# A change to a kernel

A Trainium2 kernel in Tile for eight cores. Each change is traced through the code before it is run; then its result is given, and at the end why.

## The inputs

From the reference program:

~~~python
D_MODEL = 1024
BATCH = 1
SEQ = 2048
DEPTH = 1
N_MIXERS = 4
N_HEADS = 16
HEAD_DIM = D_MODEL // N_HEADS
D_FF = ((8 * D_MODEL // 3 + 127) // 128) * 128
SHORT_CONV_K = 3
CONFORMER_K = 31
FFN_CONV_K = 3
FOX_Q_BLOCK = 128
MOBA_BLOCK = 256
MOBA_TOPK = 3
MOBA_Q_CHUNK = 64
ALIBI_MAX_EXP = 8.0
RMS_EPS = 1e-6
LN_EPS = 1e-5
NEG_INF = -1e30
kernel_name = 'hybrid_interleaved_conv_fox_moba_block'
_drawn_inputs = setup_float32
def setup_float32(seed: int = 0) -> dict:
    key = jax.random.key(0)
    ks = iter(jax.random.split(key, 40))
    f32 = jnp.float32
    D = D_MODEL
    def w(shape, fan_in, mult=1.0):
        return jax.random.normal(next(ks), shape, f32) * (mult * fan_in ** -0.5)
    def gain(shape):
        return 1.0 + 0.02 * jax.random.normal(next(ks), shape, f32)
    def bias(shape):
        return 0.02 * jax.random.normal(next(ks), shape, f32)
    n_a, n_b, n_c, n_d = [len(range(m, DEPTH, N_MIXERS)) for m in range(N_MIXERS)]
    return {
        'x': jax.random.normal(next(ks), (BATCH, SEQ, D), f32),
        'c': jax.random.normal(next(ks), (BATCH, D), f32),
        'ln_mix_g': gain((DEPTH, D)),
        'ln_ffn_g': gain((DEPTH, D)),
        'ada_w': w((DEPTH, D, 6 * D), D, 0.5),
        'ada_b': bias((DEPTH, 6 * D)),
        'ffn_up': w((DEPTH, D, 2 * D_FF), D),
        'ffn_conv': w((DEPTH, FFN_CONV_K, D_FF), FFN_CONV_K),
        'ffn_down': w((DEPTH, D_FF, D), D_FF),
        'sc_in': w((n_a, D, 3 * D), D),
        'sc_conv': w((n_a, SHORT_CONV_K, D), SHORT_CONV_K),
        'sc_out': w((n_a, D, D), D),
        'cf_in': w((n_b, D, 2 * D), D),
        'cf_dw': w((n_b, CONFORMER_K, D), CONFORMER_K),
        'cf_dw_b': bias((n_b, D)),
        'cf_ln_g': gain((n_b, D)),
        'cf_ln_b': bias((n_b, D)),
        'cf_out': w((n_b, D, D), D),
        'fox_in': w((n_c, D, 3 * D + N_HEADS), D),
        'fox_bf': jax.random.uniform(next(ks), (n_c, N_HEADS), f32, 1.0, 4.0),
        'fox_qn': gain((n_c, HEAD_DIM)),
        'fox_kn': gain((n_c, HEAD_DIM)),
        'fox_out': w((n_c, D, D), D),
        'moba_in': w((n_d, D, 3 * D), D),
        'moba_qn': gain((n_d, HEAD_DIM)),
        'moba_kn': gain((n_d, HEAD_DIM)),
        'moba_out': w((n_d, D, D), D),
    }
def setup_float32(seed=0):
    import zlib
    import numpy as np
    out = dict(_drawn_inputs(seed))
    spreads = {}
    factors = {'ln_mix_g': 4.511, 'ln_ffn_g': 39.138}
    for name, (base, spread) in spreads.items():
        noise = np.random.default_rng([zlib.crc32(name.encode()), seed]).standard_normal(out[name].shape)
        drawn = base * np.exp(spread * noise) if base else spread * noise
        out[name] = jnp.asarray(drawn.astype(out[name].dtype))
    for name, factor in factors.items():
        out[name] = (out[name] * factor).astype(out[name].dtype)
    return out
def setup_inputs():
    return {k: jnp.asarray(v).astype(jnp.bfloat16) for k, v in setup_float32(0).items()}
~~~

## The kernel

This version passes the check below.

~~~python
import concourse.bass as bass
import concourse.tile as tile
from concourse import mybir
from concourse.libnrt import PhysicalAddress
from concourse.masks import make_identity
from concourse.replica_groups import get_dma_mask_from_physical, logical_to_physical_core_id
BF = mybir.dt.bfloat16
F32 = mybir.dt.float32
ACT = mybir.ActivationFunctionType
ALU = mybir.AluOpType
D = 1024
DFF = 2816
NJ = DFF // 128
RMS_EPS = 1e-6
GROUPS = [list(range(8))]
PIECES = ((0, 0, 512), (0, 512, 512), (1, 0, 256), (1, 256, 256), (1, 512, 256), (1, 768, 128), (1, 896, 128))
def input_shard_spec():
    return {}
def kernel(tc, ins, outs):
    nc = tc.nc
    x = ins["x"][0]
    out = outs[0][0]
    with (
        tc.sbuf_pool(name="cst", bufs=1) as cst,
        tc.sbuf_pool(name="wk", bufs=1) as wk,
        tc.sbuf_pool(name="tmp", bufs=3) as tmp,
        tc.sbuf_pool(name="wpool", bufs=1) as wp,
        tc.psum_pool(name="psum", bufs=8) as pp,
        tc.manual_schedule(engines={mybir.EngineType.PE, mybir.EngineType.SP}),
    ):
        def psum(dt=F32):
            return pp.tile([128, 512 if dt == F32 else 1024], dt, name="ps", tag="ps")
        def after(load, inst):
            tc.add_manual_dep(
                load.ins, inst.ins.name,
                mybir.DependencyInfo(mybir.DependencyClass.Sync, mybir.DependencyReason.DATA),
                reason="leave the DMA engines to the exchange",
            )
        def to_all(cc, sem, dst, src):
            for arm in tc.SwitchCoreId([mybir.EngineType.Pool], n=128):
                rank = arm.logical % 8
                me = logical_to_physical_core_id(arm.logical)
                peers = [logical_to_physical_core_id(arm.logical - rank + r) for r in range(8)]
                masks = [get_dma_mask_from_physical(me, p) if p != me else 0xFFFF for p in peers]
                free, engines = set(range(16)), {}
                for p, m in sorted(zip(peers, masks), key=lambda pm: bin(pm[1]).count("1")):
                    pick = sorted(e for e in free if m >> e & 1)[:2]
                    free -= set(pick)
                    engines[p] = sum(1 << e for e in pick)
                send = []
                for p in peers:
                    to = PhysicalAddress.from_phys(p)
                    send.append(
                        bass.RemoteDMATransfer(
                            dma_engine_mask=engines[p], src=src,
                            dst=bass.Dst(dst(rank), rid=to.rid, pnc=to.pnc, write_sem=sem.sem),
                        )
                    )
                cc.remote_dma_fused(send)
        c_sb = cst.tile([128, 8], BF, name="c_sb")
        ada1 = cst.tile([128, 8, 256], BF, name="ada1")
        xin = [wk.tile([128, D], BF, name=f"x{t}", tag="e2k", bufs=6) for t in range(2)]
        xh = wk.tile([32, 128], BF, name="xh")
        rows = cst.tile([98, 128], BF, name="rows")
        b1 = cst.tile([2, 128], BF, name="b1")
        b2 = cst.tile([4, 128], BF, name="b2")
        lnm = cst.tile([8, 128], BF, name="lnm")
        ada_w = ins["ada_w"][0].rearrange("(p j) n -> p j n", j=8)
        sc_in = ins["sc_in"][0].rearrange("(k p) n -> p k n", p=128)
        off = {"b": 0, "c": D, "x": 2 * D}
        win = {}
        def load_in(typ, half, q=None, ks=(0, 8)):
            if (typ, half) not in win:
                win[typ, half] = wp.tile([128, 8, 512], BF, name="wbig", tag="wbig", bufs=6)
            o, n = (0, 512) if q is None else (q * 256, 256)
            c0 = off[typ] + half * 512 + o
            k0, k1 = ks
            return nc.sync.dma_start(
                out=win[typ, half][:, k0:k1, o : o + n], in_=sc_in[:, k0:k1, c0 : c0 + n]
            )
        for arm in tc.SwitchCoreId([mybir.EngineType.SP], n=128):
            rank = arm.logical % 8
            r0, c0 = rank * 256, rank * 256
            nc.sync.dma_start(out=ada1[:, 0:6], in_=ada_w[:, 0:6, c0 : c0 + 256])
            nc.sync.dma_start(out=c_sb[:], in_=ins["c"][0].rearrange("(p j) -> p j", j=8))
            nc.sync.dma_start(out=ada1[:, 6:8], in_=ada_w[:, 6:8, c0 : c0 + 256])
            nc.sync.dma_start(out=b1[:], in_=ins["ada_b"][0][c0 : c0 + 256].rearrange("(r c) -> r c", c=128))
            h0 = (r0 + 2044) % 2048
            nc.sync.dma_start(out=xh[:], in_=x[h0 : h0 + 4, :].rearrange("t (k p) -> (t k) p", p=128))
            nc.sync.dma_start(out=xin[1][:], in_=x[r0 + 128 : r0 + 256, :])
            nc.sync.dma_start(out=xin[0][:, 0:576], in_=x[r0 : r0 + 128, 0:576])
            nc.sync.dma_start(out=xin[0][:, 576:1024], in_=x[r0 : r0 + 128, 576:1024])
            nc.sync.dma_start(out=lnm[:], in_=ins["ln_mix_g"][0].rearrange("(k p) -> k p", p=128))
            load_in("c", 0, 0, (0, 4))
        pid = nc.vector.partition_id()
        nc.sync.dma_start(out=rows[0:24], in_=ins["sc_conv"][0].rearrange("t (k p) -> (t k) p", p=128))
        nc.sync.dma_start(out=rows[24:32], in_=ins["ln_ffn_g"][0].rearrange("(k p) -> k p", p=128))
        nc.sync.dma_start(out=rows[32:98], in_=ins["ffn_conv"][0].rearrange("t (k p) -> (t k) p", p=128))
        m1 = cst.tile([16, 128], F32, name="m1")
        m2 = cst.tile([32, 128], BF, name="m2")
        xT = wk.tile([128, 8, 272], BF, name="xT")[:, :, 12:272]
        hT = wk.tile([128, 8, 272], BF, name="hT")[:, :, 12:272]
        with tc.collective(replica_groups=GROUPS, shared_outs=[m1[:], m2[:]], sems=2) as cc:
            with tc.manual_schedule(
                engines={mybir.EngineType.DVE, mybir.EngineType.Activation, mybir.EngineType.Pool}
            ):
                warm = cst.tile([128, 256], BF, name="warm")
                nc.vector.memset(warm[:], 0.0)
                ident = cst.tile([128, 128], BF, name="ident")
                make_identity(nc, ident[:])
                identf = cst.tile([128, 128], F32, name="identf")
                ones = cst.tile([128, 128], BF, name="ones")
                nc.vector.memset(ones[:], 1.0 / D)
                mhalf = cst.tile([128, 4], F32, name="mhalf")
                nc.vector.memset(mhalf[:], -0.5)
                maskt = cst.tile([128, 8], F32, name="maskt")
                nc.vector.memset(maskt[:], 1.0)
                nc.vector.memset(maskt[:, 0:1], 0.0)
                mask = cst.tile([128, 1], F32, name="mask")
                nc.vector.tensor_copy(identf[:], ident[:])
                nc.vector.tensor_copy(mask[:], maskt[:, bass.ds(pid, 1)])
                cs = cst.tile([128, 8], BF, name="cs")
                nc.scalar.activation(cs[:], warm[:, 0:8], ACT.Silu)
                nc.scalar.activation(cs[:], c_sb[:], ACT.Silu)
                ps_w, misc = psum(), psum()
                ps_n = [psum() for _ in range(4)]
                def keep_warm(n, cols=256):
                    for _ in range(n):
                        nc.tensor.matmul(
                            ps_w[:, 0:cols], lhsT=warm[:, 0:128], rhs=warm[:, 0:cols], start=True, stop=True
                        )
                def squares(t, n):
                    junk = tmp.tile([128, 768], BF, name="junk", tag="f4")
                    junk2 = tmp.tile([128, 512], BF, name="junk2", tag="ta")
                    ma = wk.tile([128, 1], F32, name=f"ma{t}")
                    mb = wk.tile([128, 1], F32, name=f"mb{t}")
                    nc.scalar.activation(junk[:, 0:n], xin[t][:, 0:n], ACT.Square, scale=1.0 / 32.0, accum_out=ma[:])
                    nc.vector.scalar_tensor_tensor(
                        junk2[:, 0 : 1024 - n], xin[t][:, n:1024], 1.0 / D, xin[t][:, n:1024], ALU.mult, ALU.mult,
                        accum_out=mb[:],
                    )
                    return ma, mb
                def inv_rms(ma, mb, name):
                    ms = wk.tile([128, 1], F32, name=f"ms_{name}")
                    nc.gpsimd.tensor_scalar(ms[:], ma[:], mb[:], RMS_EPS, ALU.add, ALU.add)
                    r = wk.tile([128, 1], F32, name=f"r_{name}")
                    nc.gpsimd.tensor_tensor(r[:], ms[:], mhalf[:, 0:1], ALU.pow)
                    return r
                def diag(r):
                    n = r.shape[0]
                    dg = wk.tile([n, n], BF, name=f"dg_{r.name}")
                    nc.vector.tensor_scalar(dg[:], ident[0:n, 0:n], r[:], None, ALU.mult)
                    return dg
                def raw(t, ps):
                    for k in range(8):
                        nc.tensor.transpose(
                            ps[:, k * 128 : k * 128 + 128], xin[t][:, k * 128 : (k + 1) * 128], ident[:]
                        )
                def raw_out(t, ps):
                    nc.scalar.activation(
                        xT[:, :, 4 + t * 128 : 132 + t * 128], ps[:].rearrange("p (k t) -> p k t", k=8), ACT.Copy
                    )
                def normed(t, dg):
                    for k in (0, 2, 4, 6, 1, 3, 5, 7):
                        nc.tensor.matmul(
                            ps_n[2 * t + k % 2][:, (k // 2) * 128 : (k // 2) * 128 + 128],
                            lhsT=xin[t][:, k * 128 : (k + 1) * 128], rhs=dg[:], start=True, stop=True,
                        )
                def halo(c0, rhs):
                    nc.tensor.matmul(misc[:, c0 : c0 + 32], lhsT=xh[:], rhs=rhs, start=True, stop=True)
                    return misc[:, c0 : c0 + 32].rearrange("p (t k) -> p k t", k=8)
                four = wk.tile([32, 4], F32, name="four")
                nc.vector.tensor_reduce(
                    four[:], identf[0:32, 0:32].rearrange("p (t k) -> p t k", k=8), mybir.AxisListType.X, ALU.add
                )
                same = wk.tile([32, 32], F32, name="same")
                nc.vector.tensor_copy(
                    same[:].rearrange("p (t k) -> p t k", k=8), four[:].unsqueeze(2).to_broadcast([32, 4, 8])
                )
                keep_warm(15)
                ps_x = [psum(BF), psum(BF)]
                for h in range(2):
                    for j in range(8):
                        nc.tensor.matmul(
                            ps_n[3][:, h : h + 1], lhsT=ada1[:, j, h * 128 : h * 128 + 128], rhs=cs[:, j : j + 1],
                            start=j == 0, stop=j == 7,
                        )
                m1c = cst.tile([128, 2], BF, name="m1c")
                sqh = wk.tile([32, 1], F32, name="sqh")
                junkh = wk.tile([32, 128], BF, name="junkh")
                nc.vector.scalar_tensor_tensor(junkh[:], xh[:], 1.0 / D, xh[:], ALU.mult, ALU.mult, accum_out=sqh[:])
                nc.vector.tensor_copy(m1c[:], ps_n[3][:, 0:2])
                keep_warm(2, 128)
                nc.tensor.matmul(ps_n[1][0:32, 0:1], lhsT=same[:], rhs=sqh[:], start=True, stop=True)
                nc.tensor.matmul(ps_n[2][0:2, 0:128], lhsT=m1c[:], rhs=ident[:], start=True, stop=True)
                msh = wk.tile([32, 1], F32, name="msh")
                nc.vector.tensor_scalar(msh[:], ps_n[1][0:32, 0:1], RMS_EPS, None, ALU.add)
                m1s = cst.tile([2, 128], F32, name="m1s")
                m1_ready = nc.vector.tensor_tensor(m1s[:], ps_n[2][0:2, 0:128], b1[:], ALU.add)
                rh = wk.tile([32, 1], F32, name="rh")
                nc.gpsimd.tensor_tensor(rh[:], msh[:], mhalf[0:32, 0:1], ALU.pow)
                to_all(cc, cc.sems[0], lambda r: m1[2 * r : 2 * r + 2, :], m1s[:])
                cc.wait_inc(cc.sems[0], 16, acquire=[m1[:]])
                raw(1, ps_x[1])
                sq1 = squares(1, 768)
                xhT = halo(0, ident[0:32, 0:32])
                r1 = inv_rms(*sq1, "1")
                sq0 = squares(0, 576)
                r0 = inv_rms(*sq0, "0")
                raw(0, ps_x[0])
                nc.tensor.matmul(ps_w[:, 16:24], lhsT=lnm[:], rhs=ident[0:8, 0:8], start=True, stop=True)
                nc.tensor.transpose(ps_w[:, 0:16], m1[:], identf[0:16, 0:16])
                nc.scalar.activation(xT[:, :, 0:4], xhT, ACT.Copy)
                gm = cst.tile([128, 8], F32, name="gm")
                nc.vector.tensor_copy(gm[:], ps_w[:, 16:24])
                dg1 = diag(r1)
                normed(1, dg1)
                gs1 = cst.tile([128, 8], F32, name="gs1")
                sh1 = cst.tile([128, 8], F32, name="sh1")
                nc.vector.scalar_tensor_tensor(gs1[:], ps_w[:, 8:16], 1.0, gm[:], ALU.add, ALU.mult)
                nc.vector.tensor_copy(sh1[:], ps_w[:, 0:8])
                def modulated(t, k):
                    src = ps_n[2 * t + k % 2][:, (k // 2) * 128 : (k // 2) * 128 + 128]
                    dst = hT[:, k, 4 + t * 128 : 132 + t * 128]
                    if k % 2 == 0:
                        nc.vector.tensor_scalar(dst, src, gs1[:, k : k + 1], sh1[:, k : k + 1], ALU.mult, ALU.add)
                    else:
                        nc.scalar.activation(
                            dst, src, ACT.Identity, bias=sh1[:, k : k + 1], scale=gs1[:, k : k + 1]
                        )
                for k in range(4):
                    modulated(1, k)
                dg0, dgh = diag(r0), diag(rh)
                for k in range(4, 8):
                    modulated(1, k)
            after(load_in("c", 0, 0, (4, 8)), m1_ready)
            load_in("x", 0, 0)
            pid_sp = nc.sync.partition_id()
            nc.sync.dma_start(
                out=b2[:],
                in_=ins["ada_b"][0][bass.ds(pid_sp * 512 + 2048, 512)].rearrange("(r c) -> r c", c=128),
            )
            load_in("c", 0, 1)
            load_in("x", 0, 1)
            ada2 = wp.tile([128, 8, 512], BF, name="ada2", tag="L8", bufs=4, padded_shape=[128, 8, 528])
            for q in range(2):
                load_in("c", 1, q)
                load_in("x", 1, q)
            nc.sync.dma_start(
                out=ada2[:],
                in_=ada_w[:, :, bass.ds(pid_sp * 512 + 2048, 512)],
            )
            load_in("b", 0)
            load_in("b", 1)
            up = ins["ffn_up"][0].rearrange("(k p) n -> p k n", p=128)
            down = ins["ffn_down"][0].rearrange("(k p) n -> p k n", p=128)
            wu = {}
            wd = []
            def load_ffn(qs):
                for q in qs:
                    for typ, o in (("u", 0), ("g", DFF)):
                        w = wp.tile([128, 8, 256], BF, name="wup", tag="wup", bufs=11)
                        nc.sync.dma_start(out=w[:], in_=up[:, :, o + q * 256 : o + q * 256 + 256])
                        wu[typ, q] = w
                    for i in {4: (0,), 5: (1,), 6: (2,), 9: (3,), 10: (4, 5)}.get(q, ()):
                        n = min(4, NJ - 4 * i)
                        w = wp.tile([128, 4, D], BF, name="wbig", tag="wbig", bufs=6)
                        nc.sync.dma_start(out=w[:, :n], in_=down[:, 4 * i : 4 * i + n, :])
                        wd.append(w)
            def mm_in(ps, typ, j, k, a=0, b=260):
                nc.tensor.matmul(
                    ps[:, 0 : b - a], lhsT=win[typ, j // 4][:, k, (j % 4) * 128 : (j % 4) * 128 + 128],
                    rhs=hT[:, k, a:b], start=k == 0, stop=k == 7,
                )
            cv = wp.tile([128, 8, 264], F32, name="cv", tag="L8", bufs=4)[:, :, 0:258]
            def conv_mix(j, pc, px):
                cx = tmp.tile([128, 260], BF, name="cx")
                nc.scalar.activation(cx[:], pc[:, 0:260], ACT.Copy)
                p = tmp.tile([128, 260], F32, name="p", tag="ta")
                nc.vector.tensor_tensor(p[:], px[:, 0:260], cx[:], ALU.mult)
                t1 = tmp.tile([128, 258], F32, name="t1", tag="tb")
                nc.scalar.activation(t1[:], p[:, 2:260], ACT.Copy, scale=cols[:, 16 + j : 17 + j])
                t2 = tmp.tile([128, 258], F32, name="t2", tag="tc")
                nc.vector.scalar_tensor_tensor(t2[:], p[:, 1:259], cols[:, 8 + j : 9 + j], t1[:], ALU.mult, ALU.add)
                nc.vector.scalar_tensor_tensor(cv[:, j, :], p[:, 0:258], cols[:, j : j + 1], t2[:], ALU.mult, ALU.add)
            cols = cst.tile([128, 98], F32, name="cols")
            grp = {(typ, j): psum() for typ in ("c", "x") for j in (0, 1)}
            def first_c(ks, a, b):
                for k in ks:
                    for j in (0, 1):
                        nc.tensor.matmul(
                            grp["c", j][:, a:b], lhsT=win["c", 0][:, k, j * 128 : j * 128 + 128], rhs=hT[:, k, a:b],
                            start=k == 0, stop=k == 7,
                        )
            first_c(range(4), 132, 260)
            with tc.manual_schedule(engines={mybir.EngineType.DVE, mybir.EngineType.Activation}):
                normed(0, dg0)
                xnh = halo(32, dgh[:])
                for k in range(2):
                    modulated(0, k)
                hh = wk.tile([128, 8, 4], F32, name="hh")
                nc.vector.scalar_tensor_tensor(
                    hh[:], xnh, mask[:], gs1[:].unsqueeze(2).to_broadcast([128, 8, 4]), ALU.mult, ALU.mult
                )
                nc.vector.scalar_tensor_tensor(
                    hT[:, :, 0:4], sh1[:].unsqueeze(2).to_broadcast([128, 8, 4]), mask[:], hh[:], ALU.mult, ALU.add
                )
                for k in range(2, 8):
                    modulated(0, k)
                for t in range(2):
                    raw_out(t, ps_x[t])
                ones1 = cst.tile([128, 128], F32, name="ones1")
                nc.vector.memset(ones1[:], 1.0)
            first_c(range(4, 8), 132, 260)
            first_c(range(8), 0, 132)
            for k in range(8):
                for j in (0, 1):
                    mm_in(grp["x", j], "x", j, k)
            ps_r = psum()
            nc.tensor.matmul(ps_r[:, 0:98], lhsT=rows[:], rhs=ident[0:98, 0:98], start=True, stop=True)
            nc.vector.tensor_copy(cols[:], ps_r[:, 0:98])
            for j in (0, 1):
                conv_mix(j, grp["c", j], grp["x", j])
            for j in range(2, 8):
                pc, px = psum(), psum()
                for k in range(8):
                    mm_in(pc, "c", j, k)
                if j == 6:
                    ps_m2 = psum()
                    for b in range(4):
                        for i in range(8):
                            nc.tensor.matmul(
                                ps_m2[:, b : b + 1], lhsT=ada2[:, i, b * 128 : b * 128 + 128], rhs=cs[:, i : i + 1],
                                start=i == 0, stop=i == 7,
                            )
                    m2c = cst.tile([128, 4], BF, name="m2c")
                    nc.vector.tensor_copy(m2c[:], ps_m2[:, 0:4])
                for k in range(8):
                    mm_in(px, "x", j, k)
                conv_mix(j, pc, px)
                if j == 7:
                    ps_t2 = psum(BF)
                    nc.tensor.transpose(ps_t2[0:4, 0:128], m2c[:], ident[:])
                    m2s = cst.tile([4, 128], BF, name="m2s")
                    m2_ready = nc.vector.tensor_tensor(m2s[:], ps_t2[0:4, 0:128], b2[:], ALU.add)
                    to_all(cc, cc.sems[1], lambda r: m2[4 * r : 4 * r + 4, :], m2s[:])
                    cc.wait_inc(cc.sems[1], 16, acquire=[m2[:]])
                    wout = []
                    sc_out = ins["sc_out"][0].rearrange("(k p) n -> p k n", p=128)
                    for half in range(2):
                        w = wp.tile([128, 8, 512], BF, name=f"wout{half}", tag="L8", bufs=4)
                        for o in (0, 256):
                            c0 = half * 512 + o
                            ld = nc.sync.dma_start(out=w[:, :, o : o + 256], in_=sc_out[:, :, c0 : c0 + 256])
                            if c0 == 0:
                                after(ld, m2_ready)
                        wout.append(w)
                    load_ffn(range(8))
        gat = wk.tile([128, 8, 272], BF, name="gat")[:, :, 14:272]
        spans = ((0, 130), (130, 258))
        def b_block(h, j):
            a, b = spans[h]
            pb = psum()
            for k in range(8):
                mm_in(pb, "b", j, k, a + 2, b + 2)
            nc.vector.tensor_tensor(gat[:, j, a:b], pb[:, 0 : b - a], cv[:, j, a:b], ALU.mult)
        for j in range(8):
            b_block(0, j)
        for j in range(2):
            b_block(1, j)
        ps_c2 = psum(BF)
        nc.tensor.transpose(ps_c2[:, 0:32], m2[:], ident[0:32, 0:32])
        mod2 = cst.tile([128, 32], F32, name="mod2")
        nc.vector.tensor_copy(mod2[:], ps_c2[:, 0:32])
        gs2 = cst.tile([128, 8], F32, name="gs2")
        nc.vector.scalar_tensor_tensor(gs2[:], mod2[:, 16:24], 1.0, cols[:, 24:32], ALU.add, ALU.mult)
        sh2 = mod2[:, 8:16]
        row2 = nc.dram_tensor("row2", [8, 128], BF)
        nc.gpsimd.dma_start(out=row2[:], in_=m2[24:32, :])
        gt2 = wk.tile([128, D], BF, name="gt2", tag="e2k", bufs=6)
        nc.gpsimd.dma_start(out=gt2[:], in_=row2[:].rearrange("r c -> (r c)").unsqueeze(0).to_broadcast([128, D]))
        gt1 = mod2[:, 0:8]
        x1T = wk.tile([128, 8, 272], BF, name="x1T")[:, :, 14:272]
        h2T = wk.tile([128, 8, 272], BF, name="h2T")[:, :, 14:272]
        def out_proj(h, j):
            a, b = spans[h]
            py = psum()
            for k in range(8):
                nc.tensor.matmul(
                    py[:, 0 : b - a], lhsT=wout[j // 4][:, k, (j % 4) * 128 : (j % 4) * 128 + 128],
                    rhs=gat[:, k, a:b], start=k == 0, stop=k == 7,
                )
            nc.vector.scalar_tensor_tensor(
                x1T[:, j, a:b], py[:, 0 : b - a], gt1[:, j : j + 1], xT[:, j, 2 + a : 2 + b], ALU.mult, ALU.add
            )
            sq = tmp.tile([128, 130], BF, name="sq", bufs=10)
            nc.scalar.activation(sq[:, 0 : b - a], x1T[:, j, a:b], ACT.Square)
            return sq
        sh2m = cst.tile([128, 8], F32, name="sh2m")
        nc.vector.tensor_scalar(sh2m[:], sh2, mask[:], None, ALU.mult)
        def ssq(h, sqs):
            s0 = 2 if h == 0 else 0
            ps = psum()
            for j in range(8):
                nc.tensor.matmul(ps[:, 0:1], lhsT=sqs[j][:, s0 : s0 + 128], rhs=ones[:, 0:1], start=j == 0, stop=j == 7)
            for j in range(8 if h == 0 else 0):
                nc.tensor.matmul(ps[:, 1:3], lhsT=ones[:], rhs=sqs[j][:, 0:2], start=j == 0, stop=j == 7)
            n = 3 if h == 0 else 1
            ms = wk.tile([128, 4], F32, name=f"n_ms{h}")
            r = wk.tile([128, 4], F32, name=f"n_r{h}")
            nc.vector.tensor_scalar(ms[:, :n], ps[:, :n], RMS_EPS, None, ALU.add)
            nc.gpsimd.tensor_tensor(r[:, 0:1], ms[:, 0:1], mhalf[:, 0:1], ALU.pow)
            diag = wk.tile([128, 128], F32, name=f"diag{h}")
            nc.vector.tensor_scalar(diag[:], identf[:], r[:, 0:1], None, ALU.mult)
            if h == 0:
                rb = wk.tile([128, 2], F32, name="rb")
                nc.gpsimd.tensor_tensor(rb[:], ms[:, 1:3], mhalf[:, 0:2], ALU.pow)
                return diag, rb
            return diag
        def spread(diag, h):
            ps = psum()
            nc.tensor.matmul(ps[:, 0:128], lhsT=ones1[:], rhs=diag[:], start=True, stop=True)
            bs = wk.tile([128, 128], F32, name=f"bs{h}")
            nc.scalar.activation(bs[:], ps[:, 0:128], ACT.Copy)
            return ps, bs
        def before(r):
            u = wk.tile([128, 8, 2], F32, name="u")
            nc.vector.tensor_tensor(
                u[:], x1T[:, :, 0:2], r[:].unsqueeze(1).to_broadcast([128, 8, 2]), ALU.mult
            )
            v = wk.tile([128, 8, 2], F32, name="v")
            nc.vector.scalar_tensor_tensor(
                v[:], u[:], mask[:], gs2[:].unsqueeze(2).to_broadcast([128, 8, 2]), ALU.mult, ALU.mult
            )
            nc.vector.tensor_tensor(
                h2T[:, :, 0:2], v[:], sh2m[:].unsqueeze(2).to_broadcast([128, 8, 2]), ALU.add
            )
        def modulate(h, k, bc):
            a, b = (2, 130) if h == 0 else spans[1]
            t = tmp.tile([128, 128], F32, name="hn", bufs=4)
            if k in ((5, 7) if h == 0 else (1, 3, 5, 7)):
                nc.gpsimd.tensor_tensor(t[:], x1T[:, k, a:b], bc[1][:], ALU.mult)
                if h == 0:
                    nc.scalar.activation(
                        h2T[:, k, a:b], t[:], ACT.Identity, bias=sh2[:, k : k + 1], scale=gs2[:, k : k + 1]
                    )
                else:
                    nc.gpsimd.tensor_scalar(
                        h2T[:, k, a:b], t[:], gs2[:, k : k + 1], sh2[:, k : k + 1], ALU.mult, ALU.add
                    )
            else:
                nc.vector.scalar_tensor_tensor(
                    t[:], x1T[:, k, a:b], gs2[:, k : k + 1], bc[0][:, 0:128], ALU.mult, ALU.mult
                )
                nc.scalar.activation(h2T[:, k, a:b], t[:], ACT.Identity, bias=sh2[:, k : k + 1])
        res = wk.tile([128, 2, D], BF, name="res")
        def x1_nat(k):
            nc.sync.dma_start_transpose(out=res[:, :, k * 128 : k * 128 + 128], in_=x1T[:, k, 2:258])
        act = [wk.tile([128, 256], BF, name=f"act{j}") for j in range(NJ)]
        def mm_u(pu, j, k, a, n):
            q, o = j // 2, (j % 2) * 128
            nc.tensor.matmul(
                pu[:, 0 : n + 2], lhsT=wu["u", q][:, k, o : o + 128], rhs=h2T[:, k, a : a + n + 2],
                start=k == 0, stop=k == 7,
            )
        def mm_g(pg, j, k, a, n):
            q, o = j // 2, (j % 2) * 128
            nc.tensor.matmul(
                pg[:, 0:n], lhsT=wu["g", q][:, k, o : o + 128], rhs=h2T[:, k, a + 2 : a + n + 2],
                start=k == 0, stop=k == 7,
            )
        def glu(j, a, n, pu, pg):
            w = [cols[:, 32 + 22 * i + j : 33 + 22 * i + j] for i in range(3)]
            t1 = tmp.tile([128, 256], F32, name="f1", tag="ta")
            nc.scalar.activation(t1[:, :n], pu[:, 2 : n + 2], ACT.Copy, scale=w[2])
            t2 = tmp.tile([128, 256], F32, name="f2", tag="tb")
            nc.vector.scalar_tensor_tensor(t2[:, :n], pu[:, 1 : n + 1], w[1], t1[:, :n], ALU.mult, ALU.add)
            t3 = tmp.tile([128, 256], F32, name="f3", tag="tc")
            nc.vector.scalar_tensor_tensor(t3[:, :n], pu[:, 0:n], w[0], t2[:, :n], ALU.mult, ALU.add)
            s = tmp.tile([128, 256], F32, name="f4", tag="f4")
            nc.scalar.activation(s[:, :n], t3[:, :n], ACT.Silu)
            nc.vector.tensor_tensor(act[j][:, a : a + n], pg[:, 0:n], s[:, :n], ALU.mult)
        def ffn(j, a, n):
            pu, pg = psum(), psum()
            for k in range(8):
                mm_u(pu, j, k, a, n)
            for k in range(8):
                mm_g(pg, j, k, a, n)
            glu(j, a, n, pu, pg)
        def ffn_pair(j0, a, n, aside=None):
            ps = [(psum(), psum()) for _ in range(2)]
            for k in range(8):
                if aside and k == 6:
                    aside()
                for i in range(2):
                    mm_u(ps[i][0], j0 + i, k, a, n)
                    mm_g(ps[i][1], j0 + i, k, a, n)
            for i in range(2):
                glu(j0 + i, a, n, *ps[i])
        SPLIT = 8
        sqa = [out_proj(0, j) for j in range(8)]
        for j in range(2, 4):
            b_block(1, j)
        diag_a, rb = ssq(0, sqa)
        for j in range(4, 8):
            b_block(1, j)
        bc_a = spread(diag_a, 0)
        before(rb)
        sqb = []
        for j in range(8):
            sqb.append(out_proj(1, j))
            modulate(0, j, bc_a)
        half_b = []
        def ssq_b():
            with tc.high_priority():
                half_b.append(ssq(1, sqb))
        for k in range(8):
            x1_nat(k)
        load_ffn(range(8, NJ // 2))
        ffn_pair(0, 0, 128, ssq_b)
        ffn(2, 0, 128)
        with tc.high_priority():
            bc_b = spread(half_b[0], 1)
        for j in range(3, SPLIT):
            ffn(j, 0, 128)
            for k in {3: (1, 3, 5, 7, 0, 2), 4: (4, 6)}.get(j, ()):
                modulate(1, k, bc_b)
        for j in range(2):
            ffn(j, 128, 128)
        for j in range(2, SPLIT):
            ffn(j, 128, 128)
        for j in range(SPLIT, NJ):
            ffn(j, 0, 256)
        land = [wp.tile([128, 7 * 512], BF, name=f"land{b}", tag="L8", bufs=4) for b in range(4)]
        nc.vector.tensor_copy(land[0][:, 0:1], act[18][:, 255:256])
        with tc.collective(replica_groups=GROUPS, shared_outs=[b[:] for b in land], sems=len(PIECES)) as cc:
            last = PIECES[-1]
            tail = [wp.tile([128, 16, 128], BF, name="wup", tag="wup", bufs=11) for _ in range(2)]
            for i, w in enumerate(wd):
                n = min(4, NJ - 4 * i)
                nc.gpsimd.tensor_tensor(
                    tail[i // 4][:, (i % 4) * 4 : (i % 4) * 4 + n, :], w[:, 0:n, 896:1024],
                    gt2[:, 896:1024].unsqueeze(1).to_broadcast([128, n, 128]), ALU.mult,
                )
            for t, c0, n in PIECES:
                ps = psum()
                if (t, c0, n) == last:
                    nc.tensor.matmul(ps[:, :n], lhsT=x1T[:, 7, 130:258], rhs=ident[:], start=True, stop=False)
                    for j in range(NJ):
                        nc.tensor.matmul(
                            ps[:, :n], lhsT=act[j][:, 128:256], rhs=tail[j // 16][:, j % 16, :],
                            start=False, stop=j == NJ - 1,
                        )
                    nc.vector.tensor_copy(res[:, t, c0 : c0 + n], ps[:, :n])
                    continue
                for j in range(NJ):
                    nc.tensor.matmul(
                        ps[:, :n], lhsT=act[j][:, t * 128 : t * 128 + 128],
                        rhs=wd[j // 4][:, j % 4, c0 : c0 + n], start=j == 0, stop=j == NJ - 1,
                    )
                for i in range(0, n, 256):
                    m, c = min(n, 256), c0 + i
                    o = tmp.tile([128, 256], F32, name="o", tag="ta")
                    nc.vector.tensor_tensor(
                        o[:, :m], ps[:, i : i + m], gt2[:, c : c + m], ALU.mult
                    )
                    nc.vector.tensor_tensor(res[:, t, c : c + m], o[:, :m], res[:, t, c : c + m], ALU.add)
            def landing(i):
                t, c0, n = PIECES[i]
                if n == 128:
                    return whole(t, 768, 256)[:, :, c0 - 768 : c0 - 640]
                return whole(t, c0, n)
            def whole(t, c0, n):
                at = 7 * (c0 % 512)
                return land[2 * t + c0 // 512][:, at : at + 7 * n].rearrange("p (r n) -> p r n", r=7)
            out_r = out.rearrange("(r t p) f -> t p r f", t=2, p=128)
            for arm in tc.SwitchCoreId([mybir.EngineType.Pool, mybir.EngineType.SP, mybir.EngineType.Activation], n=128):
                rank = arm.logical % 8
                root = logical_to_physical_core_id(arm.logical - rank)
                if rank == 0:
                    cc.wait_entry_barrier(synchronizes=[b[:] for b in land])
                    total = sum(
                        bin(get_dma_mask_from_physical(logical_to_physical_core_id(arm.logical + r), root)).count("1")
                        for r in range(1, 8)
                    )
                    for i in range(len(PIECES)):
                        cc.wait_inc(cc.sems[i], total, acquire=[landing(i)])
                    for t, c0, n in PIECES[:-2] + ((1, 768, 256),):
                        nc.scalar.dma_start(out=out_r[t][:, 0, c0 : c0 + n], in_=res[:, t, c0 : c0 + n])
                        nc.sync.dma_start(out=out_r[t][:, 1:8, c0 : c0 + n], in_=whole(t, c0, n))
                else:
                    me = logical_to_physical_core_id(arm.logical)
                    to = PhysicalAddress.from_phys(root)
                    for i, (t, c0, n) in enumerate(PIECES):
                        cc.remote_dma(
                            landing(i)[:, rank - 1, :], res[:, t, c0 : c0 + n], remote_sem=cc.sems[i],
                            pid=to.pnc, routing_id=to.rid, dma_engine_mask=get_dma_mask_from_physical(me, root),
                        )
~~~

## The check

Each version is built for the chip and then run in the instruction-level simulator with its race detector on. The run must end, and the outputs must be finite and agree with the reference within bounds. A version can fail by a data race, a semaphore race, a deadlock, NaN or inf, wrong values, a read of memory that it has not written, or a refusal by the build. The simulator fills memory that was never written with NaN and refuses most reads of bytes that still belong to an earlier tile. Tile gives a tile its slot at its first write; tiles of one tag take their slots in the order in which the code first writes them, while other ready work may be reordered; a deadlock over slots is found when the kernel is built.

## Change 1, to the kernel above

~~~diff
--- before.py
+++ after.py
@@ -91,7 +91,7 @@
             nc.sync.dma_start(out=xin[0][:, 0:576], in_=x[r0 : r0 + 128, 0:576])
             nc.sync.dma_start(out=xin[0][:, 576:1024], in_=x[r0 : r0 + 128, 576:1024])
             nc.sync.dma_start(out=lnm[:], in_=ins["ln_mix_g"][0].rearrange("(k p) -> k p", p=128))
-            load_in("c", 0, 0, (0, 4))
+            load_in("c", 0, 0, (0, 6))
         pid = nc.vector.partition_id()
         nc.sync.dma_start(out=rows[0:24], in_=ins["sc_conv"][0].rearrange("t (k p) -> (t k) p", p=128))
         nc.sync.dma_start(out=rows[24:32], in_=ins["ln_ffn_g"][0].rearrange("(k p) -> k p", p=128))
@@ -160,10 +160,13 @@
                     nc.scalar.activation(
                         xT[:, :, 4 + t * 128 : 132 + t * 128], ps[:].rearrange("p (k t) -> p k t", k=8), ACT.Copy
                     )
+                def normed_at(t, k):
+                    at = 256 * (1 - t) + 128 * (k % 4 // 2)
+                    return ps_n[2 * (k // 4) + k % 2][:, at : at + 128]
                 def normed(t, dg):
-                    for k in (0, 2, 4, 6, 1, 3, 5, 7):
+                    for k in (0, 2, 1, 3, 4, 6, 5, 7):
                         nc.tensor.matmul(
-                            ps_n[2 * t + k % 2][:, (k // 2) * 128 : (k // 2) * 128 + 128],
+                            normed_at(t, k),
                             lhsT=xin[t][:, k * 128 : (k + 1) * 128], rhs=dg[:], start=True, stop=True,
                         )
                 def halo(c0, rhs):
@@ -195,6 +198,7 @@
                 nc.tensor.matmul(ps_n[2][0:2, 0:128], lhsT=m1c[:], rhs=ident[:], start=True, stop=True)
                 msh = wk.tile([32, 1], F32, name="msh")
                 nc.vector.tensor_scalar(msh[:], ps_n[1][0:32, 0:1], RMS_EPS, None, ALU.add)
+                sq1 = squares(1, 512)
                 m1s = cst.tile([2, 128], F32, name="m1s")
                 m1_ready = nc.vector.tensor_tensor(m1s[:], ps_n[2][0:2, 0:128], b1[:], ALU.add)
                 rh = wk.tile([32, 1], F32, name="rh")
@@ -202,15 +206,18 @@
                 to_all(cc, cc.sems[0], lambda r: m1[2 * r : 2 * r + 2, :], m1s[:])
                 cc.wait_inc(cc.sems[0], 16, acquire=[m1[:]])
                 raw(1, ps_x[1])
-                sq1 = squares(1, 768)
                 xhT = halo(0, ident[0:32, 0:32])
                 r1 = inv_rms(*sq1, "1")
                 sq0 = squares(0, 576)
                 r0 = inv_rms(*sq0, "0")
+                dgh = diag(rh)
                 raw(0, ps_x[0])
                 nc.tensor.matmul(ps_w[:, 16:24], lhsT=lnm[:], rhs=ident[0:8, 0:8], start=True, stop=True)
                 nc.tensor.transpose(ps_w[:, 0:16], m1[:], identf[0:16, 0:16])
+                xnhp = halo(32, dgh[:])
                 nc.scalar.activation(xT[:, :, 0:4], xhT, ACT.Copy)
+                xnh = wk.tile([128, 8, 4], F32, name="xnh")
+                nc.scalar.activation(xnh[:], xnhp, ACT.Copy)
                 gm = cst.tile([128, 8], F32, name="gm")
                 nc.vector.tensor_copy(gm[:], ps_w[:, 16:24])
                 dg1 = diag(r1)
@@ -220,7 +227,7 @@
                 nc.vector.scalar_tensor_tensor(gs1[:], ps_w[:, 8:16], 1.0, gm[:], ALU.add, ALU.mult)
                 nc.vector.tensor_copy(sh1[:], ps_w[:, 0:8])
                 def modulated(t, k):
-                    src = ps_n[2 * t + k % 2][:, (k // 2) * 128 : (k // 2) * 128 + 128]
+                    src = normed_at(t, k)
                     dst = hT[:, k, 4 + t * 128 : 132 + t * 128]
                     if k % 2 == 0:
                         nc.vector.tensor_scalar(dst, src, gs1[:, k : k + 1], sh1[:, k : k + 1], ALU.mult, ALU.add)
@@ -230,10 +237,10 @@
                         )
                 for k in range(4):
                     modulated(1, k)
-                dg0, dgh = diag(r0), diag(rh)
+                dg0 = diag(r0)
                 for k in range(4, 8):
                     modulated(1, k)
-            after(load_in("c", 0, 0, (4, 8)), m1_ready)
+            after(load_in("c", 0, 0, (6, 8)), m1_ready)
             load_in("x", 0, 0)
             pid_sp = nc.sync.partition_id()
             nc.sync.dma_start(
@@ -284,7 +291,7 @@
                 nc.vector.scalar_tensor_tensor(t2[:], p[:, 1:259], cols[:, 8 + j : 9 + j], t1[:], ALU.mult, ALU.add)
                 nc.vector.scalar_tensor_tensor(cv[:, j, :], p[:, 0:258], cols[:, j : j + 1], t2[:], ALU.mult, ALU.add)
             cols = cst.tile([128, 98], F32, name="cols")
-            grp = {(typ, j): psum() for typ in ("c", "x") for j in (0, 1)}
+            grp = {("c", j): psum() for j in (0, 1)}
             def first_c(ks, a, b):
                 for k in ks:
                     for j in (0, 1):
@@ -295,12 +302,11 @@
             first_c(range(4), 132, 260)
             with tc.manual_schedule(engines={mybir.EngineType.DVE, mybir.EngineType.Activation}):
                 normed(0, dg0)
-                xnh = halo(32, dgh[:])
                 for k in range(2):
                     modulated(0, k)
                 hh = wk.tile([128, 8, 4], F32, name="hh")
                 nc.vector.scalar_tensor_tensor(
-                    hh[:], xnh, mask[:], gs1[:].unsqueeze(2).to_broadcast([128, 8, 4]), ALU.mult, ALU.mult
+                    hh[:], xnh[:], mask[:], gs1[:].unsqueeze(2).to_broadcast([128, 8, 4]), ALU.mult, ALU.mult
                 )
                 nc.vector.scalar_tensor_tensor(
                     hT[:, :, 0:4], sh1[:].unsqueeze(2).to_broadcast([128, 8, 4]), mask[:], hh[:], ALU.mult, ALU.add
@@ -313,6 +319,7 @@
                 nc.vector.memset(ones1[:], 1.0)
             first_c(range(4, 8), 132, 260)
             first_c(range(8), 0, 132)
+            grp.update({("x", j): psum() for j in (0, 1)})
             for k in range(8):
                 for j in (0, 1):
                     mm_in(grp["x", j], "x", j, k)
~~~

### Trace

1. Hunks in order.
   - The early load of `win["c",0]` covers k 0..5 instead of 0..3.
   - `normed_at` remaps the `ps_n` banks and columns, and the order of k in `normed` changes.
   - `squares(1, 512)` moves before `m1s`, replacing `squares(1, 768)` (tags `f4`, `ta`).
   - `dgh` and the second halo matmul move up. A new SBUF tile `xnh` is copied out of `misc`.
   - `modulated` reads through `normed_at`.
   - `dg0` stands alone, and the late load covers k 6..7.
   - `grp` first holds only the "c" tiles. `hh` reads `xnh[:]`. The "x" tiles are created after `first_c`.

2. Loads. Slices 0:6 and 6:8 tile the eight k slices of `win["c",0]` columns 0:256 with no gap. `first_c(range(4), ...)` reads k 0..3 and `first_c(range(4, 8), ...)` reads 4..7, so the second depends on both DMAs. Could `after(..., m1_ready)` now block SP on itself, since `m1s` follows the square of `xin[1]` on DVE? `xin[1]` is loaded by SP inside the switch arm, ahead of the gated load. SP has issued it before it waits, so there is no cycle.

3. The map `normed_at`: bank 2*(k//4)+k%2, start 256*(1-t)+128*(k%4//2).
   - t=1: k=0 is bank 0 at 0, k=2 bank 0 at 128, k=1 bank 1 at 0, k=3 bank 1 at 128, k=4 bank 2 at 0, k=7 bank 3 at 128.
   - t=0: the same banks at 256 and 384. The last end is 512, the tile's width.
   - All sixteen blocks are distinct, and `modulated` uses the same function.

4. Does `start=True` on a later block harm an earlier block in the bank? As the Trainium skill's PSUM page states, `first_mm` clears written bits over the bank, not data. Each `normed` product is one matmul with start and stop, so nothing has yet to accumulate there. The earlier blocks remain readable.

5. Bank conflicts in `ps_n`.
   - Even k goes to banks 0 and 2, read by DVE; odd k to banks 1 and 3, read by ACT. The two readers never share a bank.
   - PE against readers: `normed(1)` is written in full before `modulated(1, k)` in the code. `normed(0, dg0)` then writes columns 256..511 of banks still being read for t=1, which is new.
   - The columns are disjoint, but the PSUM page warns that a different address in the same bank and quadrant still collides, so ordering is needed. Tile serializes any same-bank pair of two engines within one tensor. Each `normed(0)` matmul therefore waits for that bank's `modulated(1)` reads, and `modulated(0)` waits for the writes.
   - Old contents: `m1c` reads `ps_n[3][:, 0:2]`, `msh` reads `ps_n[1]` and `m1s` reads `ps_n[2]`, all before `normed(1)` in the code and so held by the same tracking.

6. PSUM slots, eight of tag `ps`.
   - Live by `normed(1)`: `ps_w`, `misc`, `ps_n` x4, `ps_x` x2, exactly eight. The next first writes are c0 and c1 in `first_c(range(4), 132, 260)`, before `normed(0)` on the in-order PE.
   - Question: all four `ps_n` now live until `modulated(0, ...)`, and `ps_x` until `raw_out`, both after `first_c`. Are two slots free? `ps_w` ends with `nc.vector.tensor_copy(sh1[:], ps_w[:, 0:8])`. `misc` formerly ended at `hh`, after `first_c`. It now ends at `nc.scalar.activation(xnh[:], xnhp, ACT.Copy)`, before it.
   - That makes two slots for two tiles, with no spare. Neither release depends on PE work at or after `first_c`, so no cycle arises.

7. The "x" tiles: `mm_in(grp["x", j], ...)` makes their first writes after `normed(0)`, `modulated(0, ...)` and `raw_out`. Those release four `ps_n` and two `ps_x` slots without needing x. x0, x1 and `ps_r` then fit. `conv_mix` reads `grp["x", j]` after the update.

8. Cross-engine order in the moved part.
   - DVE: `m1c`, `msh`, square of `xin[1]`, `m1s`, square of `xin[0]`, `dgh`, `gm`, `dg1`, `gs1`, `sh1`.
   - Pool: `rh`, `to_all`, `wait_inc`, `r1`, `r0`. `rh` needs only `msh`, so `dgh` does not wait for the exchange.
   - PE: `raw(1)`, first halo, `raw(0)`, lnm product, `m1` transpose, second halo, `normed(1)`. The second halo needs `dgh`, which needs no PE work after `msh`'s product.
   - ACT: Square 1, Square 0, the `xT` halo copy, the `xnh` copy, odd `modulated(1)`.
   - Each chain runs forward, so no hang is found. `to_all`, its increments and `wait_inc` are untouched.

9. `misc` conflicts: the second halo writes columns 32:64 before ACT's copy of columns 0:32 in the code. The bank rule makes ACT wait for both matmuls, and `xnh` comes after on the same engine.

10. Shapes and values.
    - `squares(1, 512)`: ACT writes `junk[:, 0:512]`; DVE writes `junk2[:, 0:512]` from columns 512:1024, exactly `junk2`'s width. The weights are (1/32)² and 1/1024, so the sum is the same mean square. Two tiles each of `f4` and `ta` fit in three slots.
    - `xnhp` is the view `"p (t k) -> p k t"`, [128, 8, 4], matching `xnh`. `dgh` is [32, 32] from `ident[0:32, 0:32]`.
    - `hh` takes SBUF operands, all starting at partition 0, and `mask[:]`. That is legal on DVE, and the fp32 value is unchanged.

11. Space. `xnh` adds 128 B per partition. Sums with each slot rounded up to 32 B: cst 9632, wk 53600, tmp 20672, wpool 49152+45056+33792 = 128000. Total 211904 against about 212,800, so about 900 B remain. Any scratch inside `make_identity` is not printed.

12. `normed(0)` needs `dg0 = diag(r0)`, written on DVE between `modulated(1, 3)` and `modulated(1, 4)`. `first_c` on columns 132:260 reads only t=1's span, 4+128 to 260. Every read has its earlier writer.

13. Weighing. No fault is met. The riskiest new access is `normed(0)` writing banks whose other half is being read for t=1, closed by same-bank serialization within a tensor. Next is the exact slot count, closed by the `xnh` copy releasing `misc` before `first_c`. The forecast is that the version passes.

Verdict before the run: it passes the check (chance of passing: 90 in 100).

### Result

The version passed the check.

## Why change 1 passed

A near version deadlocked:

~~~text
concourse.bass_interp.DeadlockException: Deadlock detected!
Tile ps_1717 (needed by I-1719, InstMatmult from kernel.py::295) is waiting for a slot of tag 'ps' (without tag= or offset=, a tile's tag is its name) of pool 'psum' (bufs=8); all of that tag's slots are held by ps_1438, ps_1439, ps_1440, ps_1441, ps_1442, ps_1462, ps_1463, ps_1716.
If the tiles on a line above must be live at the same time, raise bufs= for their tag or give some of them another tag.
Core 0, ins I-1720, InstMatmult from kernel.py::295 deadlocked waiting for instruction I-1719, InstMatmult from kernel.py::295 to start in instruction I-1720
[cut]
~~~

From that version to this one:

~~~diff
--- before.py
+++ after.py
@@ -215,5 +215,8 @@
                 nc.tensor.matmul(ps_w[:, 16:24], lhsT=lnm[:], rhs=ident[0:8, 0:8], start=True, stop=True)
                 nc.tensor.transpose(ps_w[:, 0:16], m1[:], identf[0:16, 0:16])
+                xnhp = halo(32, dgh[:])
                 nc.scalar.activation(xT[:, :, 0:4], xhT, ACT.Copy)
+                xnh = wk.tile([128, 8, 4], F32, name="xnh")
+                nc.scalar.activation(xnh[:], xnhp, ACT.Copy)
                 gm = cst.tile([128, 8], F32, name="gm")
                 nc.vector.tensor_copy(gm[:], ps_w[:, 16:24])
@@ -300,10 +303,9 @@
             with tc.manual_schedule(engines={mybir.EngineType.DVE, mybir.EngineType.Activation}):
                 normed(0, dg0)
-                xnh = halo(32, dgh[:])
                 for k in range(2):
                     modulated(0, k)
                 hh = wk.tile([128, 8, 4], F32, name="hh")
                 nc.vector.scalar_tensor_tensor(
-                    hh[:], xnh, mask[:], gs1[:].unsqueeze(2).to_broadcast([128, 8, 4]), ALU.mult, ALU.mult
+                    hh[:], xnh[:], mask[:], gs1[:].unsqueeze(2).to_broadcast([128, 8, 4]), ALU.mult, ALU.mult
                 )
                 nc.vector.scalar_tensor_tensor(
~~~

The riskiest place is the `ps` tag with its eight slots. The new `normed_at` puts both token halves in every `ps_n` bank, so all four `ps_n` tiles stay live until `modulated(0, ...)`. With two `ps_x` tiles that makes six. `grp["c", 0]` and `grp["c", 1]` need the other two when `first_c(range(4), 132, 260)` first writes them, so `ps_w` and `misc` must both end earlier. `ps_w` ends at the copy into `sh1`. `misc` ends at `nc.scalar.activation(xnh[:], xnhp, ACT.Copy)`, whose halo matmul now precedes `first_c` on PE.

The near version kept `xnh = halo(32, dgh[:])` after `first_c`, with `hh` reading PSUM. The message shows ps_1717 waiting while eight tiles hold the slots. Likely these are `misc`, four `ps_n`, two `ps_x` and c0 (ps_1716), with ps_1717 being c1. PE's order is fixed by `manual_schedule`, so the halo whose reader `hh` would end `misc` stood behind the matmul waiting for its slot.

The earlier kernel also read `misc` late. There `ps_n[2]` and `ps_n[3]` held no t=0 block and were freed by `modulated(1, k)`, which left room. The deciding rule, slots taken at first write under a fixed PE order, comes from the check's text, the code and the message.

On a chip. No chip run of this version is shown, and a pass in the simulator leaves that open.

The trace in hindsight. The forecast was right. Step 6 decided it: six long-lived tiles plus c0 and c1 make exactly eight, and the `xnh` copy frees `misc` in time. The near version's message confirms that there was no spare slot.

Step 8 is false in "Pool: `rh`, `to_all`, `wait_inc`, `r1`, `r0`". Here `cc.wait_inc`, on `cc.sems[0]` and without `block_collective=True`, executes nothing on Pool; later accesses of `m1` wait for the count. The same step's "needs no PE work after `msh`'s product" holds for `dgh`'s data only: in DVE's fixed order `dgh` stands behind `m1s`, which reads the next product, in `ps_n[2]`. That product is also ahead of the second halo on PE, so the step's no-cycle finding does not change.

The byte sums of step 11 recount to 211904, and the successful build settles its doubt over scratch in `make_identity`.

To carry over. When a repacking of PSUM makes tiles live longer across a fixed-order PE stretch, count the slots at each new tile's first write, and check that enough holders for the new tiles are released without needing a PE instruction queued behind that write.
